# A change to a kernel

A Trainium2 kernel in raw Bass. Each change is traced through the code before it is run; then its result is given, and at the end why.

## The inputs

From the reference program:

~~~python
D_MODEL = 1024
BATCH = 1
SEQ = 256
DEPTH = 1
POOL_WIDTH = D_MODEL // 2
POOL_WINDOWS = (2, 4, 8, 16)
N_POOL_GROUPS = len(POOL_WINDOWS)
POOL_GROUP = POOL_WIDTH // N_POOL_GROUPS
N_HEADS = 8
HEAD_DIM = 64
ATTN_WIDTH = N_HEADS * HEAD_DIM
MOBA_BLOCK = 256
MOBA_TOPK = 3
Q_CHUNK = 32
D_FF = 4 * D_MODEL
N_BRANCHES = 2
IN_WIDTH = POOL_WIDTH + 3 * ATTN_WIDTH + N_BRANCHES * D_MODEL
EPS = 1e-6
NEG = -1e30
DEPTH_2 = 2
MIX_WIDTH = D_MODEL
CONV_WIDTH = MIX_WIDTH // 2
ATT_WIDTH = MIX_WIDTH - CONV_WIDTH
N_ATT_HEADS = ATT_WIDTH // HEAD_DIM
N_CONV_GROUPS = CONV_WIDTH // HEAD_DIM
CONV_K = 3
N_MEM = 256
N_XHEADS = 4
XHEAD_DIM = D_MODEL // N_XHEADS
D_FF_2 = 2816
Q_BLOCK = 128
IN_COLS = 3 * CONV_WIDTH + 3 * ATT_WIDTH + N_ATT_HEADS
SPLITS = [CONV_WIDTH, 2 * CONV_WIDTH, 3 * CONV_WIDTH,
          3 * CONV_WIDTH + ATT_WIDTH, 3 * CONV_WIDTH + 2 * ATT_WIDTH,
          3 * CONV_WIDTH + 3 * ATT_WIDTH]
_drawn_inputs = setup_inputs
def setup_inputs(seed=0):
    out = dict(first_inputs(seed))
    for name, value in second_inputs(seed + 1).items():
        if name != "x":
            out[name + "_2"] = value
    return out
def setup_inputs(seed=0):
    import zlib
    import numpy as np
    out = dict(_drawn_inputs(seed))
    spreads = {}
    factors = {'b_gate': 8.0,
     'pool_scale': 2.986,
     'norm_mix_post': 2.843,
     'norm_mlp_pre': 3.272,
     'norm_mlp_post': 3.352,
     'g_xattn_2': 7.108,
     'g_mem_2': 4.807}
    for name, (base, spread) in spreads.items():
        noise = np.random.default_rng([zlib.crc32(name.encode()), seed]).standard_normal(out[name].shape)
        drawn = base * np.exp(spread * noise) if base else spread * noise
        out[name] = __import__('jax').numpy.asarray(drawn.astype(out[name].dtype))
    for name, factor in factors.items():
        out[name] = (out[name] * factor).astype(out[name].dtype)
    return out
~~~

## The kernel

This version passes the check below. Parts that the changes do not touch are left out, as marked.

~~~python
from contextlib import ExitStack
import numpy as np
import concourse.bass as bass
from concourse import mybir
F32 = mybir.dt.float32
F32R = mybir.dt.float32r
ALU = mybir.AluOpType
ACT = mybir.ActivationFunctionType
AX = mybir.AxisListType
P = 128
D = 1024
S = 256
TOK = S // P
KT = D // P
BT = KT // 2
HEADS, DH = 8, 64
# ... lines 17 to 27 left out
RING = 3
TRI = 3 * P
# ... lines 30 to 37 left out
TOTAL = B1_UNITS + LAYERS * LAYER
AHEAD = TOTAL + 2
assert LAYER % RING == 0 and MID % RING == 0 and FFN % RING == 0
# ... lines 41 to 59 stand in the diff
    def __init__(self, sem, names):
        self.sem, self.names, self.at = sem, names, 0
        assert len(set(names)) == len(names), names
    def upto(self, name, layer=0):
        return layer * len(self.names) + self.names.index(name) + 1
    def one(self, name):
        assert self.names[self.at] == name, (self.names[self.at], name)
        self.at += 1
        return 1
    def closed(self):
        assert self.at == len(self.names), self.names[self.at:]
def program(nc, x, mem, stream, cols, consts, sel, poolmat, poolw, gate_bias, post_gain, final_gain, out):
    with ExitStack() as ctx:
# ... lines 73 to 83 left out
        sT_hi, sT_lo = sb("sT_hi", [P, 8, S], F32R), sb("sT_lo", [P, 8, S], F32R)
        cst = sb("cst", [P, P + TRI + TRI + S])
        ident = cst[:, 0:P]
        negdist = cst[:, P:P + TRI]
        mask = cst[:, P + TRI:P + 2 * TRI]
        upto = cst[:, P + 2 * TRI:P + 2 * TRI + S]
        sel_r = sb("sel_r", [P, HEADS, P], F32R)
        ones = sb("ones", [P, 2])
        consts2 = sb("consts2", [P, 4, 2])
        colsA = sb("colsA", [P, C_B1 + LAYERS * L_COLS])
        colsL = sb("colsL", [P, L_COLS])
        gfin = sb("gfin", [P, D])
        scratch = sb("scratch", [P, D])
        stat = sb("stat", [P, 6, 6])
        soft = sb("soft", [P, 2, 16])
        inv_row = sb("inv_row", [P, S])
        inv_sq, inv_mem = sb("inv_sq", [P, S]), sb("inv_mem", [P, S])
        part = sb("part", [P, 4])
        xmax = sb("xmax", [P, 2, 8])
        rinv = sb("rinv", [P, 16])
        bcol = sb("bcol", [P, 1])
        bpick = sb("bpick", [P, HEADS])
        nlf = sb("nlf", [P, TOK, P])
        cT = sb("cT", [P, S], F32R)
        qk_tok = sb("qk_tok", [P, 2, TOK, 512])
        v_tok = sb("v_tok", [P, TOK, 512])
        qkT = sb("qkT", [P, 2, 4, S])
        Pb = sb("Pb", [P, 4, 512])
        PTb = sb("PTb", [P, 4, 512])
# ... lines 113 to 115 left out
        accT = sb("accT", [P, 4, S])
        kTx = sb("kTx", [P, KT, S])
        Vx = sb("Vx", [P, TOK, D])
# ... lines 119 to 131 stand in the diff
        gates[0] = kTx[:, 0:4, :].rearrange("p k n -> p (k n)").rearrange("p (t n) -> p t n", t=TOK)
        gates[1] = kTx[:, 4:8, :].rearrange("p k n -> p (k n)").rearrange("p (t n) -> p t n", t=TOK)
# ... lines 134 to 137 left out
        yT = PTb[:, 2:4, :].rearrange("p a n -> p (a n)").rearrange("p (c n) -> p c n", c=4)
# ... lines 139 to 149 left out
        ps = ctx.enter_context(nc.psum_tensor("ps", [P, 8, 512], F32))
# ... lines 151 to 177 left out
        b_pe, b_act, b_dve = Steps(sem("b_pe"), B1_PE), Steps(sem("b_act"), B1_ACT), Steps(sem("b_dve"), B1_DVE)
        l_pe, l_act, l_dve = Steps(sem("l_pe"), L_PE), Steps(sem("l_act"), L_ACT), Steps(sem("l_dve"), L_DVE)
        ST_X, ST_MEM, ST_WOUT, ST_NORM1, ST_MLP, ST_LAYER = range(6)
# ... lines 181 to 187 stand in the diff
            return l * NST + (ST_LAYER + i)
        def rs(tile, t):
            return stat[:, tile, 4 + t:5 + t]
        def res_of(l, i):
            return l * PER_LAYER_RES + (8 + 4 * i + 4)
        def turns_before(l, i):
            return l * PER_LAYER_TURN + (3 + i) * BT
        def quarter_of(l, i, q):
            return l * PER_LAYER_QUARTERS + (12 + 3 * i + q + 1)
        def sums_of(l, i):
            return l * PER_LAYER_SUMS + (14 + 2 * i + 2)
# ... lines 199 to 204 left out
        def two_banks(b):
            return ps[:, b:b + 2, :].rearrange("p b (k n) -> p (b k) n", k=2)
# ... lines 207 to 218 left out
        def _(sp):
            def load(r3, c):
                if not (isinstance(r3, int) and 3 * r3 + c < RING):
                    sp.wait_ge(unit_lo, upto_unit(r3, c - RING))
                if isinstance(r3, int):
                    src = stream[(3 * r3 + c) % TOTAL]
                else:
                    src = stream[bass.ds(r3 * RING + c, 1)].rearrange("a p n -> p (a n)")
# ... lines 227 to 256 left out
        def _(pe):
            def mm(bank_ap, lh, rh, start, stop):
                return nc.tensor.matmul(bank_ap, lh, rh, start=start, stop=stop)
# ... lines 260 to 324 left out
            def flipped(r3, c, part, banks, tiles=None, half_sem=None):
# ... lines 326 to 336 left out
                def one(k, f):
                    kk = 4 * part + k
                    if kk == 0:
                        hi_passes(k, f)
                        return mm(out(f), wh[:, k, tile(f)], xT_lo[:, kk, :], False, False)
                    mm(out(f), wh[:, k, tile(f)], xT_lo[:, kk, :], False, False)
                    return hi_passes(k, f)
# ... lines 344 to 366 left out
            def merged(r3, c, part, b, tiles=None, half_sem=None, between=None):
# ... lines 368 to 396 left out
                else:
                    if tiles is not None:
                        pe.wait_ge(turn_lo, tiles + BT)
# ... lines 400 to 412 left out
            def turn(src, banks, wait=None):
                for k in range(KT):
                    if wait is not None:
                        wait(k)
                    for t in range(TOK):
                        last = nc.tensor.transpose(ps[:, banks[k // 2], (k % 2) * S + t * P:(k % 2) * S + (t + 1) * P],
# ... lines 419 to 430 stand in the diff
                        rows = slice(e * DH, e * DH + DH)
                        last = mm(ps[:, 4 + e, o0:o0 + nk], qT[rows, hp, t * P:(t + 1) * P], kT[rows, hp, 0:nk],
# ... lines 433 to 438 left out
            def prob_turn(hp):
                for e in range(2):
                    for b in range(3):
                        last = nc.tensor.transpose(ps[:, 4 + e, b * P:(b + 1) * P],
# ... lines 443 to 455 stand in the diff
            pe.wait_ge(set_ready, 2)
            warm(WARM_X)
            pe.wait_ge(ident_in, 16)
            turn(res, N, wait=lambda k: pe.wait_ge(x_in[k // 4], 16))
# ... lines 460 to 464 left out
            pe.wait_ge(b_act.sem, b_act.upto("p"))
            pe.wait_ge(pool_in, 48)
            for g in range(4):
                o = ps[:, 6 + g // 2, (g % 2) * S:(g % 2) * S + S]
                pm = pmat if g < 2 else pmat2
                o0 = (g % 2) * TRI
                mm(o, p_tok[:, 0, g * P:(g + 1) * P], pm[:, o0:o0 + S], True, False)
                last = mm(o[:, P:S], p_tok[:, 1, g * P:(g + 1) * P], pm[:, o0 + S:o0 + TRI], False, True)
            last.then_inc(b_pe.sem, b_pe.one("pool_mean"))
            flipped(0, 3, 1, B)
            flipped(0, 4, 0, A)
            pe.wait_ge(b_dve.sem, BB("yT"))
            for g in range(4):
                last = mm(ps[:, 4 + g // 2, (g % 2) * S:(g % 2) * S + S], pw[:, g, :], yT[:, g, :], True, True)
            last.then_inc(b_pe.sem, b_pe.one("pool_mix"))
            flipped(0, 5, 1, A)
            pe.wait_ge(b_dve.sem, BB("qT"))
            wide(0, 6, 0, B)
            wide(0, 7, 1, B)
            for i in range(8):
                hp = i // 2
                if i == 2:
                    pe.wait_ge(b_act.sem, b_act.upto("v"))
                if i == 0:
                    pe.wait_ge(b_dve.sem, BB("kT"))
                if i in (4, 6):
                    pe.wait_ge(b_dve.sem, BB(f"gate{hp - 2}"))
                wide(0, 8 + i, i % 2, (A, B)[hp % 2])
                if i % 2 == 0:
                    if hp:
                        pe.wait_ge(b_dve.sem, BB(f"PT{hp - 1}"))
# ... lines 496 to 512 stand in the diff
            for i in range(4):
                tall(0, 20 + i, 2 * i, 4, i == 0, i == 3, xT_hi, xT_lo, tiles=BT)
            warm(WARM_NORM)
            turn(res, U, wait=lambda k: pe.wait_ge(res_ready, 2 if k < 4 else 4))
# ... lines 517 to 531 left out
            c0 = B1_UNITS - B1_MLP
# ... lines 533 to 546 left out
            with pe.Fori(0, LAYERS) as l:
# ... lines 548 to 579 left out
                def wait_act(n):
                    pe.wait_ge(l_act.sem, l_act.upto(n, l))
                def wait_dve(n):
                    pe.wait_ge(l_dve.sem, l_dve.upto(n, l))
# ... lines 584 to 586 left out
                turn(res, N, wait=lambda k: pe.wait_ge(res_ready, res_of(l, 0) - (2 if k < 4 else 0)))
# ... lines 588 to 599 left out
                wait_dve("qT")
                wide(L3, m0 + 5, 0, A)
                wide(L3, m0 + 6, 1, A)
                wait_dve("kT")
                flipped(L3, m0 + 7, 0, B)
                flipped(L3, m0 + 8, 1, B)
                wait_dve("cT")
# ... lines 607 to 613 stand in the diff
                values(0).then_inc(l_pe.sem, l_pe.one("PV0"))
# ... lines 615 to 621 stand in the diff
                values(1).then_inc(l_pe.sem, l_pe.one("PV1"))
# ... lines 623 to 660 stand in the diff
                wait_act("V1")
                tall(L3, m0 + 23, 4, 0, True, False, sT_hi, sT_lo)
                tall(L3, m0 + 24, 6, 0, False, True, sT_hi, sT_lo)
                turn(res, N, wait=lambda k: pe.wait_ge(res_ready, res_of(l, 1) - (2 if k < 4 else 0)))
# ... lines 665 to 669 left out
                flipped(L3, m0 + 28, 1, B, half_sem=l_pe.sem)
                def x_scores(h):
                    if h == 0:
                        wait_act("xqT0")
# ... lines 674 to 679 left out
                    last.then_inc(l_pe.sem, l_pe.one(f"SX{h}"))
# ... lines 681 to 716 left out
        def _(act):
            copy, square, exp = ACT.Copy, ACT.Square, ACT.Exp
# ... lines 719 to 723 left out
            def turn_round(before, banks, gain):
                for b in range(BT):
                    act.wait_ge(turn_T, before + b + 1)
                    if gain is None:
                        last = nc.scalar.activation(xT_hi[:, 2 * b:2 * b + 2, :], tiles_of(banks[b]), copy)
                    else:
                        for k in (2 * b, 2 * b + 1):
                            last = nc.scalar.activation(xT_hi[:, k, :], tiles_of(banks[b])[:, k % 2, :], copy,
                                                        scale=gain[:, k:k + 1])
                    last.then_inc(turn_hi, 1)
            def squares(src, tile, before):
                for t in range(TOK):
                    if t or not isinstance(before, int) or before:
                        act.wait_ge(sums, before + t)
                    ap = src(t)
                    out_ = scratch[:, 0:ap.free_size()]
                    if len(ap.shape) == 3:
                        out_ = out_.rearrange("p (a n) -> p a n", a=ap.shape[1])
                    nc.scalar.activation(out_, ap, square, accum_out=stat[:, tile, t:t + 1]).then_inc(sums, 1)
# ... lines 743 to 751 left out
            def probs(hp):
                for e in range(2):
                    h = 2 * hp + e
                    for t, (o0, nk) in enumerate(((0, P), (P, S))):
                        pr = Pb[:, 2 * (hp % 2) + e, o0:o0 + nk]
# ... lines 757 to 762 stand in the diff
                act.wait_ge(unit_used, upto_unit(r3, c))
            def projected(banks, dst, tile):
                for t in range(TOK):
                    last = nc.scalar.activation(dst(t), ps[:, banks[t], :], copy, scale=rs(tile, t))
# ... lines 767 to 769 left out
            def wait_pe1(n):
                act.wait_ge(b_pe.sem, b_pe.upto(n))
            def wait_dve1(n):
                act.wait_ge(b_dve.sem, b_dve.upto(n))
            def did1(ins, n):
                ins.then_inc(b_act.sem, b_act.one(n))
            act.wait_ge(set_ready, 1)
            nc.scalar.activation(scratch[:, 0:2], ones[:], copy).then_inc(table_ready, 1)
# ... lines 778 to 780 left out
            for k in range(4):
                nc.scalar.activation(w_hi[:, 0, k * 512:(k + 1) * 512], raw[:, 0, k * 512:(k + 1) * 512],
                                     copy).then_inc(first_hi if k < 3 else unit_hi, 1)
# ... lines 784 to 797 left out
            nc.scalar.activation(sel_r[:], sel_in, copy).then_inc(sel_ready, 1)
            wait_pe1("pool_mix")
            for g in range(4):
                last = nc.scalar.activation(sT_hi[:, g, :], ps[:, 4 + g // 2, (g % 2) * S:(g % 2) * S + S], copy,
                                            scale=colsA[:, C_PSCALE + g:C_PSCALE + g + 1])
# ... lines 803 to 806 left out
            used(0, 7)
            did1(projected(B, lambda t: v_tok[:, t, :], T_FFN), "v")
# ... lines 809 to 822 stand in the diff
            round_unit(0, 21)
            turn_round(BT, (0, 1, 2, 3), None)
# ... lines 825 to 830 left out
            c0 = B1_UNITS - B1_MLP
            round_unit(0, c0 + 2)
            squares(res_t, T_FFN, 8)
            def sq_round(jr, j, tile):
                act.wait_ge(sq_ready, jr + j + 1)
                nc.scalar.activation(sT_hi[:, tile:tile + 4, :], sq, copy).then_inc(sq_hi, 1)
# ... lines 837 to 873 left out
            with act.Fori(0, LAYERS) as l:
                L3 = l * (LAYER // 3)
                def wait_pe(n):
                    act.wait_ge(l_pe.sem, l_pe.upto(n, l))
                def wait_dve(n):
                    act.wait_ge(l_dve.sem, l_dve.upto(n, l))
                def did(ins, n):
                    ins.then_inc(l_act.sem, l_act.one(n))
                def ffn(which, base):
                    fb = l * (2 * FB)
                    f0 = which * FB
                    if which == 0:
                        act.wait_ge(cols_ready, l + 1)
# ... lines 887 to 893 stand in the diff
                    def hid_round(jr, j, k0=0):
                        act.wait_ge(hid_ready, fb + jr + (f0 + j + 1))
                        nc.scalar.activation(sT_hi[:, k0:k0 + 2, :], hid, copy).then_inc(hid_hi, 1)
                    def gate_crossing(jr, j, b=0):
# ... lines 898 to 900 left out
                        nc.scalar.activation(gate_cross, cross_of(b), copy).then_inc(gate_crossed, 1)
                    def up_crossing(r3, c, jr, j, b=0):
# ... lines 903 to 905 left out
                        nc.scalar.activation(up_cross, cross_of(b + 2), copy).then_inc(up_crossed, 1)
# ... lines 907 to 948 left out
                nc.scalar.activation(forget_cols(w_hi, m0 + 4)[:, :, 0:HEADS], forget_raw(m0 + 4), copy).then_inc(unit_hi, 1)
# ... lines 950 to 952 left out
                wait_dve("fabs")
                did(nc.scalar.activation(f_exp[0:HEADS], f_abs[0:HEADS], exp, scale=-1.0), "fexp")
                act.wait_ge(l_act.sem, l_act.upto("fexp", l))
# ... lines 956 to 960 left out
                wait_dve("cum")
                did(nc.scalar.activation(cT[0:HEADS, :], f_cum[0:HEADS], copy), "cT_hi")
                unit(10)
# ... lines 964 to 984 stand in the diff
                wait_dve("y")
                for c in range(4):
                    last = nc.scalar.activation(sT_hi[:, c, :], accT[:, c, :], copy, scale=colsL[:, L_CONV + c:L_CONV + c + 1])
# ... lines 988 to 999 stand in the diff
                used(L3, m0 + 20)
                did(projected(B, lambda t: Vx[:, t, 512:1024], T_MEM), "V1")
                for i in range(23, 27):
# ... lines 1003 to 1009 stand in the diff
                unit(29)
                unit(30)
                act.wait_ge(rstd, rstd_done(in_layer(l, ST_XAT)))
                for h in range(XH):
                    wait_dve(f"xneg{h}")
                    for t in range(TOK):
                        last = nc.scalar.activation(Pb[:, h, t * S:(t + 1) * S], ps[:, h, t * S:(t + 1) * S], exp,
                                                    scale=rs(T_XAT, t), bias=xmax[:, 1, 2 * h + t:2 * h + t + 1],
# ... lines 1018 to 1035 left out
        def _(dve):
            sub, mul, add, mx = ALU.subtract, ALU.mult, ALU.add, ALU.max
# ... lines 1038 to 1042 left out
            def rest(dst, src, hi, gain=None):
                if gain is None:
                    return nc.vector.tensor_tensor(dst, src, hi.bitcast(F32), sub)
                return stt(out=dst, in0=src, scalar=gain, in1=hi.bitcast(F32), op0=mul, op1=sub)
            def turn_rest(before, banks, gain):
                for b in range(BT):
                    dve.wait_ge(turn_hi, before + b + 1)
                    if gain is None:
                        last = rest(xT_lo[:, 2 * b:2 * b + 2, :], tiles_of(banks[b]), xT_hi[:, 2 * b:2 * b + 2, :])
                    else:
                        for k in (2 * b, 2 * b + 1):
                            last = rest(xT_lo[:, k, :], tiles_of(banks[b])[:, k % 2, :], xT_hi[:, k, :], gain[:, k:k + 1])
                    last.then_inc(turn_lo, 1)
# ... lines 1056 to 1069 left out
                return last
            def pair(ap, hp):
# ... lines 1072 to 1086 stand in the diff
            def wait_act1(n):
                dve.wait_ge(b_act.sem, b_act.upto(n))
            def wait_own1(n):
                dve.wait_ge(b_dve.sem, b_dve.upto(n))
            def did1(ins, n):
                ins.then_inc(b_dve.sem, b_dve.one(n))
# ... lines 1093 to 1114 left out
            did1(nc.vector.tensor_copy(yT, two_banks(6)), "yT")
# ... lines 1116 to 1118 left out
            wait_act1("ypT_hi")
# ... lines 1120 to 1124 left out
            did1(nc.vector.tensor_tensor(kT, two_banks(0), over(inv_row, 4), mul), "kT")
            rest_unit(0, 8)
            rest_unit(0, 9)
            rest_unit(0, 10)
# ... lines 1129 to 1138 stand in the diff
                    dve.wait_ge(sums, 4)
                for t in range(TOK):
                    last = stt(out=gates[hp][:, t, :], in0=ps[:, (A, B)[hp % 2][t], :], scalar=rs(T_FFN, t),
                               in1=gbias[:, hp * 512:(hp + 1) * 512], op0=mul, op1=add)
# ... lines 1143 to 1156 stand in the diff
            for half in range(2):
                for t in range(TOK):
# ... lines 1159 to 1193 left out
            c0 = B1_UNITS - B1_MLP
# ... lines 1195 to 1246 left out
            with dve.Fori(0, LAYERS) as l:
                L3 = l * (LAYER // 3)
                def wait_pe(n):
                    dve.wait_ge(l_pe.sem, l_pe.upto(n, l))
                def wait_act(n):
                    dve.wait_ge(l_act.sem, l_act.upto(n, l))
                def wait_own(n):
                    dve.wait_ge(l_dve.sem, l_dve.upto(n, l))
                def did(ins, n):
                    ins.then_inc(l_dve.sem, l_dve.one(n))
# ... lines 1257 to 1325 left out
                did(nc.vector.tensor_tensor(inv_sq[:], inv_row[:], inv_row[:], mul), "inv_sq")
# ... lines 1327 to 1332 left out
                did(nc.vector.tensor_tensor_reduce(out=bpick[:], in0=ident[:, 0:HEADS], in1=colsL[:, L_BF:L_BF + HEADS],
                                                   scale=1.0, scalar=0.0, op0=mul, op1=add, accum_out=bcol[:]), "bcol")
                unit(5)
                used(L3, m0 + 3)
                did(nc.vector.tensor_tensor(kT, two_banks(2), over(inv_row, 4), mul), "kT")
# ... lines 1338 to 1340 left out
                did(nc.vector.tensor_tensor(f_lo[hi], ps[lo, 4, 0:S], inv_row[lo, :], mul), "f_lo")
                did(nc.vector.tensor_tensor(f_hi[hi], ps[hi, 4, 0:S], inv_row[hi, :], mul), "f_hi")
                wait_own("f_hi")
# ... lines 1344 to 1347 left out
                wait_act("fln")
                did(stt(out=f_neg[hi], in0=f_all[hi], scalar=0.0, in1=f_ln[hi], op0=ALU.min, op1=sub, reverse1=True), "logf")
                wait_own("logf")
# ... lines 1351 to 1354 left out
                wait_act("cT_hi")
                did(nc.vector.tensor_tensor(cT[lo, :], f_cum[hi], cT[hi, :].bitcast(F32), sub), "cT")
# ... lines 1357 to 1359 left out
                wait_pe("S0")
                did(nc.vector.memset(uT[:, :, 0:2], 0.0), "pad")
                did(masked(0), "soft0")
# ... lines 1363 to 1368 stand in the diff
                wait_act("zc")
                wait_own("inv_sq")
                did(nc.vector.tensor_tensor(zcT, zcT, over(inv_sq, 4), mul), "zcs")
# ... lines 1372 to 1392 stand in the diff
                        w = colsL[:, L_WCONV + 4 * tap + c:L_WCONV + 4 * tap + c + 1]
                        src = uT[:, c, tap:tap + S]
                        if tap == 0:
                            last = nc.vector.tensor_scalar(accT[:, c, :], src, w, None, mul)
                        else:
                            last = stt(out=accT[:, c, :], in0=src, scalar=w, in1=accT[:, c, :], op0=mul, op1=add)
# ... lines 1399 to 1404 stand in the diff
                wait_own("u")
# ... lines 1406 to 1414 stand in the diff
                did(nc.vector.tensor_tensor(zbT, zbT, over(inv_row, 4), mul), "zbs")
                wait_own("cv0")
# ... lines 1417 to 1422 stand in the diff
                did(conv(2), "cv2")
                wait_own("cv2")
                did(nc.vector.tensor_tensor(accT[:, :, :], accT[:, :, :], zbT, mul), "y")
                unit(18)
                wait_act("yc_hi")
                wait_own("y")
# ... lines 1429 to 1454 stand in the diff
                used(L3, m0 + 22)
                for half in range(2):
# ... lines 1457 to 1460 left out
                wait_own("resconv")
# ... lines 1462 to 1467 left out
                did(nc.vector.tensor_scalar(xqT[:, 4:6, :], tiles_of(2), XDH ** -0.5, None, mul), "xqT1")
                used(L3, m0 + 28)
                did(nc.vector.tensor_scalar(xqT[:, 6:8, :], tiles_of(3), XDH ** -0.5, None, mul), "xqT2")
# ... lines 1471 to 1478 left out
                def x_norm(h):
# ... lines 1480 to 1482 left out
                    for t in range(TOK):
                        pr = Pb[:, h, t * S:(t + 1) * S]
# ... lines 1485 to 1513 left out
        def _(pool):
# ... lines 1515 to 1532 left out
            for hp in range(PAIRS):
                if hp == 1:
                    pool.wait_ge(b_pe.sem, b_pe.upto("pool_mean"))
                if hp >= 2:
                    pool.wait_ge(b_dve.sem, b_dve.upto(f"soft{hp - 2}"))
# ... lines 1538 to 1541 left out
            for i, n_sums, tile in ((ST_WOUT, 8, T_MIX), (ST_NORM1, 10, T_FFN), (ST_MLP, 14, T_MIX)):
                pool.wait_ge(sums, n_sums)
                if i != ST_NORM1:
                    nc.gpsimd.tensor_tensor(stat[:, T_MIX, 0:2], part[:, 0:2], part[:, 2:4], ALU.add).then_inc(part_sum, 1)
                    pool.wait_ge(part_sum, 1 if i == ST_WOUT else 2)
                statistic(i, tile, D)
            pool.wait_ge(cols_in, 16)
            with pool.Fori(0, LAYERS) as l:
# ... lines 1550 to 1556 stand in the diff
                        pool.wait_ge(sums, sums_of(l, n_sum))
                    statistic(in_layer(l, i), tile, width)
            pool.wait_ge(sums, sums_of(LAYERS, 0))
# ... lines 1560 to 1601 left out
def _constants():
# ... lines 1603 to 1608 left out
    upto = ok.T[0:P, :].astype(np.float32)
# ... lines 1610 to 1651 left out
~~~

## The check

Each version is built for the chip and then run in the instruction-level simulator with its race detector on. The run must end, and the outputs must be finite and agree with the reference within bounds. A version can fail by a data race, a semaphore race, a deadlock, NaN or inf, wrong values, a read of memory that it has not written, or a refusal by the build. The simulator fills memory that was never written with NaN and refuses most reads of bytes that still belong to an earlier tile. The race detector takes semaphore waits and drains, with what follows from them, as order. Queue order serves between TensorE's matmuls and transposes, except in the row-tile case below; on another engine it does not order a compute instruction's write after an earlier compute instruction's read, whatever the distance. It also counts as data races, when nothing orders them, two engines on one PSUM bank and 32-partition quadrant, reads included; two matmuls from different row tiles of one tiling mode into one bank and quadrant; and two Pool instructions in which different Q7 cores both read or both write the same 16 partitions, the cores being counted from each operand's start partition. A wait on an engine's compute instruction covers its earlier compute instructions. Most reads of SBUF or PSUM bytes last written under another tensor's name are refused, padding included.

## Change 1, to the kernel above

~~~diff
--- before.py
+++ after.py
@@ -41,19 +41,22 @@
 C_MIXPRE, C_MLPPRE, C_PSCALE, C_B1 = 0, 8, 16, 20
 L_FFN1, L_MIX, L_MEM, L_XAT, L_FFN2, L_CONV, L_ATT, L_WCONV, L_BF, L_COLS = 0, 8, 16, 24, 32, 40, 44, 48, 60, 68
 B1_PE = ["pool_mean", "pool_mix", "S0", "PT0", "PV0", "S1", "PT1", "PV1", "S2", "PT2",
-         "PV2", "S3", "PT3", "PV3", "To"]
-B1_ACT = ["p", "ypT_hi", "v", "exp0", "exp1", "exp2", "exp3",
-          "sig0", "sig1", "sig2", "sig3", "oT_hi"]
-B1_DVE = ["yT", "qT", "ypT_lo", "kT", "soft0", "gate0", "rinv0", "PT0", "O0", "soft1", "gate1", "rinv1", "PT1",
-          "O1", "soft2", "gate2", "rinv2", "PT2", "O2", "soft3", "gate3", "rinv3", "PT3", "O3", "oT_lo",
+         "PV2", "S3", "PT3", "PV3"]
+B1_ACT = ["p", "ypT_hi", "v", "exp0", "oT_hi0", "exp1", "oT_hi1", "exp2", "oT_hi2", "exp3",
+          "sig0", "sig1", "sig2", "sig3", "oT_hi3"]
+B1_DVE = ["yT", "qT", "ypT_lo", "kT", "soft0", "gate0", "rinv0", "pn0", "PT0", "soft1", "oT_lo0", "gate1", "rinv1", "pn1", "PT1",
+          "soft2", "oT_lo1", "gate2", "rinv2", "pn2", "PT2", "soft3", "oT_lo2", "gate3", "rinv3", "pn3", "PT3", "oT_lo3",
           "m1", "m2q0", "m2q1", "mh0", "m2q2", "m2q3", "mh1", "postmix", "postmlp"]
-L_PE = ["S0", "PT0", "PV0", "S1", "PT1", "PV1", "S2", "PT2", "PV2", "S3", "PT3", "PV3", "To", "ssq",
+L_PE = ["S0", "PT0", "PV0", "S1", "PT1", "PV1", "S2", "PT2", "PV2", "S3", "PT3", "PV3", "ssq",
         "XQ2", "SX0", "SX1", "SX2", "PX0", "SX3", "PX1", "PX2", "PX3"]
-L_ACT = ["fexp", "fln", "v", "cT_hi", "zc", "exp0", "exp1", "zb", "exp2", "exp3", "yc_hi", "ysq",
-         "oT_hi", "V1", "xqT0", "xexp0", "xexp1", "xexp2", "xexp3", "PX2", "PX3"]
-L_DVE = ["inv_sq", "qT", "bcol", "kT", "f_lo", "f_hi", "f", "fabs", "logf", "cum", "cT", "pad", "soft0", "rinv0", "PT0", "zcs", "u", "O0", "soft1",
-         "rinv1", "PT1", "O1", "soft2", "rinv2", "PT2", "cv0", "KT0", "O2", "soft3", "zbs", "cv1", "rinv3", "PT3",
-         "cv2", "y", "ycT_lo", "O3", "KT1", "oT_lo", "ysum", "V0", "ssq", "resconv", "xqT1", "xqT2",
+L_ACT = ["fexp", "fln", "v", "cT_hi", "zc", "exp0", "oT_hi0", "osq0", "exp1", "zb", "oT_hi1", "osq1", "exp2",
+         "oT_hi2", "osq2", "exp3", "yc_hi", "ysq",
+         "oT_hi3", "osq3", "V1", "xqT0", "xexp0", "xexp1", "xexp2", "xexp3", "PX2", "PX3"]
+L_DVE = ["inv_sq", "qT", "bcol", "kT", "f_lo", "f_hi", "f", "fabs", "logf", "cum", "cT", "pad", "soft0", "rinv0", "pn0", "PT0",
+         "zcs", "u", "oT_lo0", "soft1",
+         "rinv1", "pn1", "PT1", "oT_lo1", "soft2", "rinv2", "pn2", "PT2", "cv0", "KT0", "oT_lo2", "soft3", "zbs", "cv1", "rinv3",
+         "pn3", "PT3",
+         "cv2", "y", "ycT_lo", "KT1", "oT_lo3", "ysum", "osum", "V0", "ssq", "resconv", "xqT1", "xqT2",
          "xm0", "xneg0", "xm1", "xneg1", "xr0", "xn0", "xm2", "xneg2", "xr1", "xn1", "PX0", "xm3", "xneg3", "xr2", "xn2", "PX1",
          "xr3", "xn3"]
 class Steps:
@@ -119,13 +122,13 @@
         q_tok, k_tok = qk_tok[:, 0], qk_tok[:, 1]
         qT, kT = qkT[:, 0], qkT[:, 1]
         zcT = cu[:, 0].rearrange("p t n -> p (t n)").rearrange("p (c n) -> p c n", c=4)
-        ysum = zcT[:, 0, :]
+        ysum, osum = zcT[:, 0, :], zcT[:, 1, :]
         zbT = zb_tok[:, :, :].rearrange("p t n -> p (t n)").rearrange("p (c n) -> p c n", c=4)
         xqT = qkT[:, :, :, :].rearrange("p a k n -> p (a k) n")
         mem_tok = kTx[:, :, :].rearrange("p k n -> p (k n)").rearrange("p (t n) -> p t n", t=TOK)
         f_lo, f_hi, f_all, f_abs, f_exp, f_ln, f_neg, f_cum = (
             PTb[:, i // 2, (i % 2) * S:(i % 2) * S + S] for i in range(8))
-        o_tok, ysq = q_tok, k_tok.rearrange("p t n -> p (t n)").rearrange("p (c n) -> p c n", c=4)
+        osq, ysq = (a.rearrange("p t n -> p (t n)").rearrange("p (c n) -> p c n", c=4) for a in (q_tok, k_tok))
         gate_sum, gate_act, up_sum, hid = (tiles2(Pb[:, i, :]) for i in range(4))
         gate_scaled, gate_cross, up_cross = (tiles2(PTb[:, i, :]) for i in range(3))
         gates = [None] * 4
@@ -181,7 +184,7 @@
         ST_FFN1, ST_MIX, ST_ATT, ST_CONV, ST_XAT, ST_FFN2, NST = range(7)
         T_FFN, T_MEM, T_MIX, T_CONV, T_ATT, T_XAT = range(6)
         SQ_TILE = (0, 0, 4)
-        PER_LAYER_RES, PER_LAYER_TURN, PER_LAYER_QUARTERS, PER_LAYER_SUMS = 16, 6 * BT, 15, 10
+        PER_LAYER_RES, PER_LAYER_TURN, PER_LAYER_QUARTERS, PER_LAYER_SUMS = 16, 6 * BT, 15, 8
         def rstd_done(i):
             return 3 * i + 3
         def in_layer(l, i):
@@ -419,12 +422,6 @@
                                                    src[:, t, k * P:(k + 1) * P], ident)
                     if k % 2 == 1:
                         last.then_inc(turn_T, 1)
-            def turn_half(src, banks, k0):
-                for k in range(4):
-                    for t in range(TOK):
-                        last = nc.tensor.transpose(ps[:, banks[k // 2], (k % 2) * S + t * P:(k % 2) * S + (t + 1) * P],
-                                                   src[:, t, (k0 + k) * P:(k0 + k + 1) * P], ident)
-                return last
             def scores(hp, forget):
                 for t, (o0, nk) in enumerate(((0, P), (P, S))):
                     for e in range(2):
@@ -443,13 +440,11 @@
                                                    Pb[:, 2 * (hp % 2) + e, b * P:(b + 1) * P], ident)
                 return last
             def values(hp):
-                for e in range(2):
-                    h = 2 * hp + e
-                    pt = PTb[:, 2 * (hp % 2) + e, :]
-                    c0 = TRI + e * DH
-                    mm(ps[:, 4, c0:c0 + DH], pt[:, 0:P], v_tok[:, 0, h * DH:(h + 1) * DH], True, True)
-                    mm(ps[:, 5, c0:c0 + DH], pt[:, P:2 * P], v_tok[:, 0, h * DH:(h + 1) * DH], True, False)
-                    last = mm(ps[:, 5, c0:c0 + DH], pt[:, 2 * P:3 * P], v_tok[:, 1, h * DH:(h + 1) * DH], False, True)
+                for t, (q0, p0, p1) in enumerate(((0, 0, S), (P, S, TRI))):
+                    for e in range(2):
+                        h = 2 * hp + e
+                        last = mm(ps[e * DH:(e + 1) * DH, 7, q0:S], v_tok[:, t, h * DH:(h + 1) * DH],
+                                  PTb[:, 2 * (hp % 2) + e, p0:p1], t == 0, t == 1)
                 return last
             A, B, N, U = (0, 1), (2, 3), (4, 5, 6, 7), (0, 1, 2, 3)
             BB = lambda n: b_dve.upto(n)
@@ -496,17 +491,15 @@
                         values(hp - 1).then_inc(b_pe.sem, b_pe.one(f"PV{hp - 1}"))
                     scores(hp, False).then_inc(b_pe.sem, b_pe.one(f"S{hp}"))
                 else:
-                    pe.wait_ge(b_act.sem, b_act.upto(f"exp{hp}"))
+                    pe.wait_ge(b_dve.sem, BB(f"pn{hp}"))
                     prob_turn(hp).then_inc(b_pe.sem, b_pe.one(f"PT{hp}"))
             pe.wait_ge(b_dve.sem, BB("gate3"))
             def values3():
                 pe.wait_ge(b_dve.sem, BB("PT3"))
                 values(3).then_inc(b_pe.sem, b_pe.one("PV3"))
             tall(0, 16, 0, 0, True, False, sT_hi, sT_lo, between=values3)
-            pe.wait_ge(b_dve.sem, BB("O3"))
-            turn_half(o_tok, (6, 7), 0).then_inc(b_pe.sem, b_pe.one("To"))
             tall(0, 17, 2, 0, False, True, sT_hi, sT_lo)
-            pe.wait_ge(b_dve.sem, BB("oT_lo"))
+            pe.wait_ge(b_dve.sem, BB("oT_lo3"))
             tall(0, 18, 4, 4, True, False, sT_hi, sT_lo)
             tall(0, 19, 6, 4, False, True, sT_hi, sT_lo)
             turn(m_tok, (0, 1, 2, 3), wait=lambda k: pe.wait_ge(b_dve.sem, BB("mh0" if k < 4 else "mh1")))
@@ -607,7 +600,7 @@
                 scores(0, True).then_inc(l_pe.sem, l_pe.one("S0"))
                 wait_act("v")
                 flipped(L3, m0 + 9, 0, A)
-                wait_act("exp0")
+                wait_dve("pn0")
                 prob_turn(0).then_inc(l_pe.sem, l_pe.one("PT0"))
                 flipped(L3, m0 + 10, 1, A)
                 wait_dve("PT0")
@@ -615,7 +608,7 @@
                 scores(1, True).then_inc(l_pe.sem, l_pe.one("S1"))
                 wait_act("zc")
                 flipped(L3, m0 + 11, 0, B)
-                wait_act("exp1")
+                wait_dve("pn1")
                 prob_turn(1).then_inc(l_pe.sem, l_pe.one("PT1"))
                 flipped(L3, m0 + 12, 1, B)
                 wait_dve("PT1")
@@ -623,38 +616,40 @@
                 scores(2, True).then_inc(l_pe.sem, l_pe.one("S2"))
                 pe.wait_ge(mem_in, l * 16 + 32)
                 def mem_wait(k):
-                    if k == 4:
+                    if k == 2:
                         wait_act("zb")
-                turn(mem_tok, (6, 7, 2, 3), wait=mem_wait)
+                    elif k == 6:
+                        wait_dve("oT_lo1")
+                turn(mem_tok, (6, 2, 3, 7), wait=mem_wait)
                 tl = turns_before(l, 2)
                 wait_dve("u")
                 flipped(L3, m0 + 13, 0, A, tiles=tl)
-                wait_act("exp2")
+                wait_dve("pn2")
                 prob_turn(2).then_inc(l_pe.sem, l_pe.one("PT2"))
                 flipped(L3, m0 + 14, 1, A, tiles=tl)
                 wait_dve("PT2")
                 values(2).then_inc(l_pe.sem, l_pe.one("PV2"))
                 scores(3, True).then_inc(l_pe.sem, l_pe.one("S3"))
                 flipped(L3, m0 + 15, 0, B)
-                wait_act("exp3")
+                wait_dve("pn3")
                 prob_turn(3).then_inc(l_pe.sem, l_pe.one("PT3"))
                 flipped(L3, m0 + 16, 1, B)
                 wait_dve("PT3")
                 values(3).then_inc(l_pe.sem, l_pe.one("PV3"))
                 wait_dve("KT0")
                 wide(L3, m0 + 17, 0, A)
-                wait_dve("O3")
-                turn_half(o_tok, (4, 5), 0).then_inc(l_pe.sem, l_pe.one("To"))
                 wide(L3, m0 + 18, 1, A)
                 wait_dve("KT1")
                 wide(L3, m0 + 19, 0, B)
                 wide(L3, m0 + 20, 1, B)
                 wait_dve("V0")
-                for t in range(TOK):
-                    last = mm(ps[:, 0, 2 * t:2 * t + 2], ysum[:, t * P:(t + 1) * P], ones[:, 0:2], True, True)
+                for i, row in enumerate((ysum, osum)):
+                    for t in range(TOK):
+                        c = 4 * i + 2 * t
+                        last = mm(ps[:, 0, c:c + 2], row[:, t * P:(t + 1) * P], ones[:, 0:2], True, True)
                 last.then_inc(l_pe.sem, l_pe.one("ssq"))
                 wait_dve("ycT_lo")
-                wait_dve("oT_lo")
+                wait_dve("oT_lo3")
                 tall(L3, m0 + 21, 0, 4, True, False, sT_hi, sT_lo)
                 tall(L3, m0 + 22, 2, 4, False, True, sT_hi, sT_lo)
                 wait_dve("ssq")
@@ -757,6 +752,9 @@
                         last = nc.scalar.activation(pr, pr, exp, scale=-1.0, bias=soft[:, 0, 8 * t + h:8 * t + h + 1],
                                                     accum_out=soft[:, 1, 8 * t + h:8 * t + h + 1])
                 return last
+            def turned_values(hp, gain):
+                return nc.scalar.activation(sT_hi[:, 4 + hp, :], ps[:, 7, 0:S], copy,
+                                            scale=1.0 if gain is None else gain[:, hp:hp + 1])
             A, B, N, U = (0, 1), (2, 3), (4, 5, 6, 7), (0, 1, 2, 3)
             res_t = lambda t: res[:, t, :]
             def used(r3, c):
@@ -809,14 +807,17 @@
             round_unit(0, 10)
             for hp in range(PAIRS):
                 round_unit(0, 11 + 2 * hp)
+                if hp:
+                    wait_pe1(f"PV{hp - 1}")
+                    did1(turned_values(hp - 1, None), f"oT_hi{hp - 1}")
                 wait_dve1(f"soft{hp}")
                 did1(probs(hp), f"exp{hp}")
                 round_unit(0, 12 + 2 * hp)
             for i in range(4):
                 wait_dve1(f"gate{i}")
                 did1(nc.scalar.activation(gates[i], gates[i], ACT.Sigmoid), f"sig{i}")
-            wait_pe1("To")
-            did1(nc.scalar.activation(sT_hi[:, 4:8, :], ps[:, 6:8, :].rearrange("p b (k n) -> p (b k) n", k=2), copy), "oT_hi")
+            wait_pe1("PV3")
+            did1(turned_values(3, None), "oT_hi3")
             act.dma_start(gpost, post_gain).then_inc(gpost_in, 16)
             round_unit(0, 19)
             round_unit(0, 20)
@@ -887,7 +888,7 @@
                     g = colsL[:, (L_FFN1, L_FFN2)[which]:][:, 0:KT]
                     turn_round(turns_before(l, 0 if which == 0 else 5), U, g)
                     round_unit(L3, base + 2)
-                    squares(res_t, T_FFN, sums_of(l, (0, 4)[which]) - 2)
+                    squares(res_t, T_FFN, sums_of(l, (0, 3)[which]) - 2)
                     def gate(jr, j):
                         act.wait_ge(gate_by_rms, fb + jr + (f0 + j + 1))
                         nc.scalar.activation(gate_act, gate_scaled, ACT.Silu).then_inc(gate_silu, 1)
@@ -964,21 +965,28 @@
                 used(L3, m0 + 8)
                 did(nc.scalar.activation(zcT, two_banks(2), copy), "zc")
                 unit(11)
+                def values_in(hp):
+                    wait_pe(f"PV{hp}")
+                    did(turned_values(hp, colsL[:, L_ATT:L_ATT + 4]), f"oT_hi{hp}")
+                    did(nc.scalar.activation(osq[:, hp, :], ps[:, 7, 0:S], square), f"osq{hp}")
                 wait_dve("soft0")
                 did(probs(0), "exp0")
                 unit(12)
                 unit(13)
+                values_in(0)
                 wait_dve("soft1")
                 did(probs(1), "exp1")
                 unit(14)
                 used(L3, m0 + 12)
                 did(nc.scalar.activation(zbT, two_banks(2), copy), "zb")
-                turn_round(turns_before(l, 2), (6, 7, 2, 3), colsL[:, L_MEM:L_MEM + KT])
+                turn_round(turns_before(l, 2), (6, 2, 3, 7), colsL[:, L_MEM:L_MEM + KT])
+                values_in(1)
                 wait_dve("soft2")
                 did(probs(2), "exp2")
                 unit(15)
                 unit(16)
                 unit(17)
+                values_in(2)
                 wait_dve("soft3")
                 did(probs(3), "exp3")
                 unit(18)
@@ -988,12 +996,7 @@
                 did(last, "yc_hi")
                 did(nc.scalar.activation(ysq, accT[:, :, :], square), "ysq")
                 unit(19)
-                wait_pe("To")
-                for c in range(4):
-                    last = nc.scalar.activation(sT_hi[:, 4 + c, :], ps[:, 4 + c // 2, (c % 2) * S:(c % 2) * S + S], copy,
-                                                scale=colsL[:, L_ATT + c:L_ATT + c + 1])
-                did(last, "oT_hi")
-                squares(lambda t: o_tok[:, t, :], T_ATT, sums_of(l, 2) - 2)
+                values_in(3)
                 unit(20)
                 unit(21)
                 unit(22)
@@ -1003,7 +1006,7 @@
                     unit(i)
                 turn_round(turns_before(l, 3), N, colsL[:, L_XAT:L_XAT + KT])
                 unit(27)
-                squares(res_t, T_XAT, sums_of(l, 3) - 2)
+                squares(res_t, T_XAT, sums_of(l, 2) - 2)
                 unit(28)
                 used(L3, m0 + 26)
                 did(nc.scalar.activation(xqT[:, 0:4, :], two_banks(0), copy, scale=XDH ** -0.5), "xqT0")
@@ -1072,15 +1075,18 @@
                 return ap.rearrange("p (t h) -> p t h", t=2)[:, :, 2 * hp:2 * hp + 2]
             def inverse_sums(hp):
                 return nc.vector.reciprocal(pair(rinv[:], hp), pair(soft[:, 1, :], hp))
+            def divided(hp):
+                for e in range(2):
+                    for t, (o0, nk) in enumerate(((0, P), (P, S))):
+                        pr = Pb[:, 2 * (hp % 2) + e, o0:o0 + nk]
+                        h = 8 * t + 2 * hp + e
+                        last = nc.vector.tensor_scalar(pr, pr, rinv[:, h:h + 1], None, mul)
+                return last
             def probs_T(hp):
                 a = 2 * (hp % 2)
                 return nc.vector.tensor_copy(PTb[:, a:a + 2, 0:TRI], ps[:, 4:6, 0:TRI])
-            def values_out(hp):
-                for t in range(TOK):
-                    o = o_tok[:, t, hp * P:(hp + 1) * P].rearrange("p (e d) -> p e d", e=2)
-                    r = rinv[:, 8 * t + 2 * hp:8 * t + 2 * hp + 2].unsqueeze(2).to_broadcast([P, 2, DH])
-                    last = nc.vector.tensor_tensor(o, ps[:, 4 + t, TRI:512].rearrange("p (e d) -> p e d", e=2), r, mul)
-                return last
+            def values_rest(hp, gain):
+                return rest(sT_lo[:, 4 + hp, :], ps[:, 7, 0:S], sT_hi[:, 4 + hp, :], None if gain is None else gain[:, hp:hp + 1])
             A, B, N, U = (0, 1), (2, 3), (4, 5, 6, 7), (0, 1, 2, 3)
             def wait_pe1(n):
                 dve.wait_ge(b_pe.sem, b_pe.upto(n))
@@ -1129,10 +1135,11 @@
             dve.wait_ge(gbias_in, 16)
             for hp in range(PAIRS):
                 wait_pe1(f"S{hp}")
-                if hp:
-                    did1(values_out(hp - 1), f"O{hp - 1}")
                 dve.wait_ge(alibi_ready, hp + 1)
                 did1(maxima(hp, lambda e: alibi[hp % 2][:, e * TRI:(e + 1) * TRI]), f"soft{hp}")
+                if hp:
+                    wait_act1(f"oT_hi{hp - 1}")
+                    did1(values_rest(hp - 1, None), f"oT_lo{hp - 1}")
                 rest_unit(0, 11 + 2 * hp)
                 used(0, 9 + 2 * hp)
                 if hp == 0:
@@ -1143,14 +1150,13 @@
                 did1(last, f"gate{hp}")
                 wait_act1(f"exp{hp}")
                 did1(inverse_sums(hp), f"rinv{hp}")
+                wait_own1(f"rinv{hp}")
+                did1(divided(hp), f"pn{hp}")
                 wait_pe1(f"PT{hp}")
                 did1(probs_T(hp), f"PT{hp}")
-                wait_own1(f"rinv{hp}")
                 rest_unit(0, 12 + 2 * hp)
-            wait_pe1("PV3")
-            did1(values_out(3), "O3")
-            wait_act1("oT_hi")
-            did1(rest(sT_lo[:, 4:8, :], two_banks(6), sT_hi[:, 4:8, :]), "oT_lo")
+            wait_act1("oT_hi3")
+            did1(values_rest(3, None), "oT_lo3")
             rest_unit(0, 19)
             wait_act1("sig3")
             used(0, 17)
@@ -1363,6 +1369,8 @@
                 unit(11)
                 wait_act("exp0")
                 did(inverse_sums(0), "rinv0")
+                wait_own("rinv0")
+                did(divided(0), "pn0")
                 wait_pe("PT0")
                 did(probs_T(0), "PT0")
                 unit(12)
@@ -1372,21 +1380,23 @@
                 used(L3, m0 + 10)
                 wait_own("zcs")
                 did(nc.vector.tensor_tensor(uT[:, :, 2:2 + S], two_banks(0), zcT, mul), "u")
-                wait_own("rinv0")
+                wait_act("osq0")
                 wait_pe("S1")
-                did(values_out(0), "O0")
+                did(values_rest(0, colsL[:, L_ATT:L_ATT + 4]), "oT_lo0")
                 did(masked(1), "soft1")
                 unit(13)
                 wait_act("exp1")
                 did(inverse_sums(1), "rinv1")
+                wait_own("rinv1")
+                did(divided(1), "pn1")
                 wait_pe("PT1")
                 did(probs_T(1), "PT1")
                 unit(14)
-                wait_own("rinv1")
+                wait_act("osq1")
                 wait_pe("S2")
-                did(values_out(1), "O1")
+                did(values_rest(1, colsL[:, L_ATT:L_ATT + 4]), "oT_lo1")
                 did(masked(2), "soft2")
-                turn_rest(turns_before(l, 2), (6, 7, 2, 3), colsL[:, L_MEM:L_MEM + KT])
+                turn_rest(turns_before(l, 2), (6, 2, 3, 7), colsL[:, L_MEM:L_MEM + KT])
                 unit(15)
                 def conv(tap):
                     for c in range(4):
@@ -1399,6 +1409,8 @@
                     return last
                 wait_act("exp2")
                 did(inverse_sums(2), "rinv2")
+                wait_own("rinv2")
+                did(divided(2), "pn2")
                 wait_pe("PT2")
                 did(probs_T(2), "PT2")
                 unit(16)
@@ -1406,9 +1418,9 @@
                 did(conv(0), "cv0")
                 used(L3, m0 + 14)
                 did(nc.vector.tensor_tensor(kTx[:, 0:4, :], two_banks(0), over(inv_mem, 4), mul), "KT0")
-                wait_own("rinv2")
+                wait_act("osq2")
                 wait_pe("S3")
-                did(values_out(2), "O2")
+                did(values_rest(2, colsL[:, L_ATT:L_ATT + 4]), "oT_lo2")
                 did(masked(3), "soft3")
                 unit(17)
                 wait_act("zb")
@@ -1417,6 +1429,8 @@
                 did(conv(1), "cv1")
                 wait_act("exp3")
                 did(inverse_sums(3), "rinv3")
+                wait_own("rinv3")
+                did(divided(3), "pn3")
                 wait_pe("PT3")
                 did(probs_T(3), "PT3")
                 wait_own("cv1")
@@ -1429,26 +1443,23 @@
                 for c in range(4):
                     last = rest(sT_lo[:, c, :], accT[:, c, :], sT_hi[:, c, :], colsL[:, L_CONV + c:L_CONV + c + 1])
                 did(last, "ycT_lo")
-                wait_pe("PV3")
-                wait_own("rinv3")
-                did(values_out(3), "O3")
                 used(L3, m0 + 16)
                 did(nc.vector.tensor_tensor(kTx[:, 4:8, :], two_banks(2), over(inv_mem, 4), mul), "KT1")
                 unit(19)
-                wait_act("oT_hi")
-                for c in range(4):
-                    last = rest(sT_lo[:, 4 + c, :], two_banks(4)[:, c, :], sT_hi[:, 4 + c, :],
-                                colsL[:, L_ATT + c:L_ATT + c + 1])
-                did(last, "oT_lo")
+                wait_act("oT_hi3")
+                did(values_rest(3, colsL[:, L_ATT:L_ATT + 4]), "oT_lo3")
                 wait_act("ysq")
                 did(nc.vector.tensor_reduce(ysum, ysq.rearrange("p c n -> p n c"), AX.X, add), "ysum")
+                wait_act("osq3")
+                did(nc.vector.tensor_reduce(osum, osq.rearrange("p c n -> p n c"), AX.X, add), "osum")
                 unit(20)
                 used(L3, m0 + 18)
                 did(projected(A, lambda t: Vx[:, t, 0:512], T_MEM), "V0")
                 unit(21)
                 unit(22)
                 wait_pe("ssq")
-                did(nc.vector.tensor_copy(stat[:, T_CONV, 0:2], ps[:, 0, 0:4:2]), "ssq")
+                nc.vector.tensor_copy(stat[:, T_CONV, 0:2], ps[:, 0, 0:4:2])
+                did(nc.vector.tensor_copy(stat[:, T_ATT, 0:2], ps[:, 0, 4:8:2]), "ssq")
                 unit(23)
                 unit(24)
                 dve.wait_ge(rstd, rstd_done(in_layer(l, ST_CONV)))
@@ -1550,7 +1561,7 @@
                 pool.wait_ge(turn_lo, turns_before(l, 0))
                 nc.gpsimd.tensor_copy(colsL[:], colsA[:, bass.ds(l * L_COLS + C_B1, L_COLS)]).then_inc(cols_ready, 1)
                 for i, (tile, n_sum, width) in enumerate((
-                        (T_FFN, 0, D), (T_MIX, 1, D), (T_ATT, 2, 512), (T_CONV, None, 512), (T_XAT, 3, D), (T_FFN, 4, D))):
+                        (T_FFN, 0, D), (T_MIX, 1, D), (T_ATT, None, 512), (T_CONV, None, 512), (T_XAT, 2, D), (T_FFN, 3, D))):
                     if n_sum is None:
                         pool.wait_ge(l_dve.sem, l_dve.upto("ssq", l))
                     else:
~~~

### Trace

**Step 1. The hunks in order.**
- Name lists: `To` and `O*` go; `pn*`, `oT_hi0..3`, `oT_lo0..3`, `osq*` and `osum` come in.
- Views: `osum` is row 1 of `zcT`; `osq` replaces `o_tok` over `q_tok`. `PER_LAYER_SUMS` goes 10 → 8.
- PE: `turn_half` is removed. `values` writes head e transposed to partitions 64e..64e+63 of bank 7.
- PE, first block: waits move from `exp` to `pn`, and from `oT_lo` to `oT_lo3`.
- PE, layer: same moves. The memory turn uses banks `(6, 2, 3, 7)` with waits at k=2 and k=6. `ssq` gains four columns.
- ACT: `turned_values` and `values_in` are added, and `squares` of `o_tok` goes.
- DVE: `divided` and `values_rest` replace `values_out`; `osum` and a second `ssq` copy are added.
- Pool: T_ATT now waits on the DVE's `ssq`.

**Step 2. Is the new `values` right in shape and accumulation?** For t=0 the operand is `PTb[..., 0:256]`, key tile 0 against queries 0..255, and the output is columns 0:256 with start. For t=1 it is 256:384, key tile 1 against queries 128..255, into columns 128:256 without start. lhsT is [128, 64], so the output has 64 partitions. Head 0 covers quadrants 0-1 and head 1 covers quadrants 2-3. The Trainium skill's PSUM page says a first matmul clears the bank's bits only on the quadrants it writes, so head 1's start leaves head 0 alone. Both matmuls of a head take all 128 rows, so no row tiles meet in bank 7. The shapes and sums hold.

**Step 3. Do the name lists match issue order in the first block?** DVE: soft0, gate0, rinv0, pn0, PT0; then soft1, oT_lo0, gate1, rinv1, pn1, PT1; last PT3, oT_lo3. ACT: exp0, oT_hi0, exp1, …, exp3, sig0..3, oT_hi3. Both agree with the lists, so `one` does not assert.

**Step 4. Bank 7 in the first block.** `pool_mean` fills banks 6-7 and DVE reads them at `yT`, for which PE waits. `values(0)` follows PT0. For hp=1, ACT waits PV0 and reads; DVE does `wait_act1("oT_hi0")` and then reads, so the two reads are apart. `values(1)` waits PT1, issued on DVE after oT_lo0, and that wait covers it. hp=3 ends with `oT_lo3`, for which PE waits before `tall(0, 18, 4, 4, ...)`. Every reuse here is ordered.

**Step 5. Can the first block stall?** At hp=1 ACT rounds unit 13 and then waits PV0. PE reaches PV0 after `wide(0, 10)`, using unit 10, which DVE finished before the loop, and PT0. PT0 needs exp0, pn0 and the PE's turn, all issued earlier. S1 follows PV0, and DVE's soft1 then oT_lo0 follow. At hp=2 ACT's unit 15 needs unit 12 used, by `wide(0, 12)` before PV1; DVE supplies unit 12 after PT0. The chain moves forward.

**Step 6. `divided`.** It scales `Pb` in place after `wait_own1(f"rinv{hp}")` and after exp; PE waits for pn. Column `8*t + 2*hp + e` is the one `soft` uses. Dividing before the transpose gives the same normalised value.

**Step 7. Layer, round 0.** ACT runs exp0, units 12 and 13, then `values_in(0)`: PV0, oT_hi0, osq0. PE reaches PV0 after PT0. DVE waits `osq0` and S1 before oT_lo0, so both ACT reads of bank 7 precede the DVE read. PE's next write, `values(1)`, follows PT1, which is later than oT_lo0 on DVE. This round holds.

**Step 8. Layer, the memory turn, l=0.** PE's order is: PV1, S2, wait `mem_in`, then `turn(mem_tok, (6, 2, 3, 7), wait=mem_wait)`. k=0,1 fill bank 6 and increment `turn_T`. k=2 waits `zb`; k=2..5 fill banks 2 and 3. At k=6, `wait_dve("oT_lo1")` stands before the transposes into bank 7, because bank 7 still holds PV1. The fourth `turn_T` increment of this turn comes after k=7.

What does oT_lo1 need? DVE runs `wait_act("osq1")`, `wait_pe("S2")`, `did(values_rest(1, ...), "oT_lo1")`. S2 is already issued. osq1 comes from ACT's `values_in(1)`.

Where does ACT issue it? Its lines are: `did(... zbT ..., "zb")`, then `turn_round(turns_before(l, 2), (6, 2, 3, 7), ...)`, then `values_in(1)`. `turn_round` loops b=0..3 with `act.wait_ge(turn_T, before + b + 1)`. Here `turns_before(0, 2)` = (3+2)*4 = 20, so b=3 waits for 24.

**Step 9. Could `turn_T` already be 24?** Turns before this one: res N, m_tok and res U in the first block, 12 increments; then, in the layer, the FFN turn and the N turn, 8 more: 20, agreeing with the constant. At k=1, 3 and 5 it reaches 21, 22 and 23. Only k=7 gives 24.

So ACT passes b=0, 1, 2 and sits at b=3 for 24. PE sits at k=6 for oT_lo1. DVE sits at osq1. ACT would issue osq1 only after b=3. The engines' streams run in order, so no one of the three can pass. The cycle needs no special timing and closes on the first layer.

**Step 10. Remaining places.** For hp=3 in the layer, DVE waits only `wait_act("oT_hi3")` before `values_rest(3, ...)`, while ACT's `osq3` reads the same `ps[:, 7, 0:S]`. DVE's wait for `osq3` comes after `osum`'s predecessors, later than the read. Its `unit(19)` matches an ACT unit issued before `values_in(3)`. Nothing keeps the two reads of bank 7 apart: a PSUM conflict, but after the point where the kernel stops. `osum` takes row 1 of `zcT`, whose readers, `zcs` and `u`, are long done. The sums constants 8 with indices 0..3 fit four square pairs per layer.

**Step 11. Weighing.** Two faults stand. The cycle ACT (`turn_T` ≥ 24) → PE (`oT_lo1`) → DVE (`osq1`) → ACT is met first and on every schedule. The `osq3` against `oT_lo3` overlap on bank 7 lies later in the same layer and is not reached. The forecast is a hang in the first layer's memory turn.

Verdict before the run: it deadlocks (chance of passing: 2 in 100).

### Result

The version deadlocked.

~~~text
DeadlockException: Deadlock detected!
simulate(): machine quiescent with 16 timeline(s) still parked — deadlock:
  Core 0: PE waits for DVE, DVE waits for ACT, ACT waits for PE.
  The program has branches, so an instruction said to be still to come may never run.
  Core 0: PE is stuck at I-2900 (Matmult, kernel.py:421): l_dve (Sem160) is 23 and must be >= 24. DVE I-6077 (TensorTensor, kernel.py:1332) adds 1 on each pass of its loop, and DVE is stuck in that loop at I-6215; 66 more instructions would add to it.
  Core 0: DVE is stuck at I-6215 (RegisterAlu, just before kernel.py:1049): l_act (Sem159) is 10 and must be >= 12. ACT I-4943 (Activation, kernel.py:955) add
~~~

## Trying a fix

Steps 8 and 9 found this: PE lacks `oT_lo1` (`l_dve` 23 of 24), DVE lacks `osq1` (`l_act` 10, at `zb`, of 12). The cut message omits ACT's wait. `values_in(1)` must precede `turn_round`; step 10's unordered bank 7 reads need a wait for `osq3`.

~~~diff
--- before.py
+++ after.py
@@ -980,6 +980,6 @@
                 used(L3, m0 + 12)
                 did(nc.scalar.activation(zbT, two_banks(2), copy), "zb")
+                values_in(1)
                 turn_round(turns_before(l, 2), (6, 2, 3, 7), colsL[:, L_MEM:L_MEM + KT])
-                values_in(1)
                 wait_dve("soft2")
                 did(probs(2), "exp2")
@@ -1447,5 +1447,5 @@
                 did(nc.vector.tensor_tensor(kTx[:, 4:8, :], two_banks(2), over(inv_mem, 4), mul), "KT1")
                 unit(19)
-                wait_act("oT_hi3")
+                wait_act("osq3")
                 did(values_rest(3, colsL[:, L_ATT:L_ATT + 4]), "oT_lo3")
                 wait_act("ysq")
~~~

PV1 precedes the memory turn on PE, so ACT can issue `osq1`, DVE can issue `oT_lo1`, and PE can reach k=7. The `L_ACT` order stays as listed. Waiting for `osq3` separates the last two reads of bank 7, and ACT needs nothing from `oT_lo3` before it. The remaining risk is a race over reused buffers or a count in left-out lines that the hang concealed; a pass is likely. Chance of passing: 85 in 100.

The patched version passed the check.

The pass confirms that the cycle is gone and that nothing left in the patched version fails the check; that version was not run on a chip. The message does say "ACT waits for PE"; where it is cut off, it shows neither the semaphore nor the count of that wait, which steps 8 and 9 read from the code. The move cures the hang. No run tested the `osq3` wait alone. That wait leaves the later `wait_act("osq3")` redundant.

## Why change 1 failed

The code decides: three in-order streams wait on each other. Before the change the values lay in banks 4 and 5, so the memory turn waited midway only for `zb`. For bank 7, the check counts unordered reads by two engines; the old squares read `o_tok` in SBUF, so `wait_act("oT_hi")` sufficed. A chip would hang too: the Trainium skill's hang-debugging page names unsatisfiable semaphore waits as a cause.

The trace in hindsight. The forecast was right, and deciding steps 8 and 9 hold. Recounted, 12 + 8 = 20 increments come before the turn. Step 9 counts turns some of whose PE lines are left out; the constant `(3 + i) * BT` supports the count.

The failing run does not settle step 10, since it stopped before `osq3` and `oT_lo3`. By the code nothing orders those two reads of bank 7 there.

To carry over. When a change makes a multi-part PE turn wait midway for another engine to release a bank, follow that release back through each engine's program order. Check that none of its producers is queued behind a wait for a part of the same turn that PE issues only after its midway wait.
